# A change to a kernel

A Trainium2 kernel in Tile. Each change is traced through the code before it is run; then its result is given, and at the end why.

## The inputs

From the reference program:

~~~python
D_MODEL = 2048
BATCH = 1
SEQ = 512
DEPTH = 1
HEAD_DIM = 128
N_HEADS_A = 8
N_HEADS_B = 8
D_A = N_HEADS_A * HEAD_DIM
D_B = N_HEADS_B * HEAD_DIM
D_MIX = D_A + D_B
Q_RANK = 512
IDX_HEADS = 16
IDX_DIM = 64
TOPK_MAX = 256
N_BUCKETS = 32
MAX_DISTANCE = 128
Q_BLOCK = 128
N_GROUPS = 4
EXPERTS_PER_GROUP = 8
N_EXPERTS = N_GROUPS * EXPERTS_PER_GROUP
EXPERT_TOPK = 2
D_EXPERT = 512
MOE_BLOCK = 128
N_MOD = 6
EPS = 1e-6
IN_COLS = (Q_RANK, HEAD_DIM, HEAD_DIM, IDX_DIM, IDX_HEADS, D_B, D_B, D_B)
D_IN = sum(IN_COLS)
kernel_name = "hymba_dsa_stickbreak_hmoe_layer"
_drawn_inputs = setup_inputs
def setup_inputs(seed: int = 0) -> dict:
    key = jax.random.key(seed)
    ks = jax.random.split(key, 24)
    f = jnp.float32
    nrm = lambda k, shape, s: jax.random.normal(k, shape, f) * s
    L, D = DEPTH, D_MODEL
    return {
        "x": nrm(ks[0], (BATCH, SEQ, D), 1.0),
        "c": nrm(ks[1], (BATCH, D), 1.0),
        "w_mod": nrm(ks[2], (L, D, N_MOD * D), 0.5 * D ** -0.5),
        "b_mod": nrm(ks[3], (L, N_MOD * D), 0.02),
        "ln1_g": 1.0 + nrm(ks[4], (L, D), 0.02),
        "w_in": nrm(ks[5], (L, D, D_IN), D ** -0.5),
        "q_norm_g": 1.0 + nrm(ks[6], (L, Q_RANK), 0.02),
        "w_q_up": nrm(ks[7], (L, Q_RANK, D_A + IDX_HEADS * IDX_DIM), Q_RANK ** -0.5),
        "q_gain": 1.0 + nrm(ks[8], (L, HEAD_DIM), 0.02),
        "k_gain": 1.0 + nrm(ks[9], (L, HEAD_DIM), 0.02),
        "rel_bias": nrm(ks[10], (N_BUCKETS, N_HEADS_A), 0.5),
        "gn_a": 1.0 + nrm(ks[11], (L, D_A), 0.02),
        "gn_b": 1.0 + nrm(ks[12], (L, D_B), 0.02),
        "w_out": nrm(ks[13], (L, D_MIX, D), D_MIX ** -0.5),
        "ln2_g": 1.0 + nrm(ks[14], (L, D), 0.02),
        "router_g": nrm(ks[15], (L, D, N_GROUPS), D ** -0.5),
        "router_e": nrm(ks[16], (L, D, N_EXPERTS), D ** -0.5),
        "w_gate": nrm(ks[17], (L, N_EXPERTS, D, D_EXPERT), D ** -0.5),
        "w_up": nrm(ks[18], (L, N_EXPERTS, D, D_EXPERT), D ** -0.5),
        "w_down": nrm(ks[19], (L, N_EXPERTS, D_EXPERT, D), D_EXPERT ** -0.5),
    }
def setup_inputs(seed=0):
    import zlib
    import numpy as np
    out = dict(_drawn_inputs(seed))
    spreads = {}
    factors = {'ln1_g': 4.006,
     'q_norm_g': 4.74,
     'q_gain': 8.0,
     'k_gain': 8.0,
     'gn_a': 8.0,
     'gn_b': 7.873,
     'ln2_g': 4.507}
    for name, (base, spread) in spreads.items():
        noise = np.random.default_rng([zlib.crc32(name.encode()), seed]).standard_normal(out[name].shape)
        drawn = base * np.exp(spread * noise) if base else spread * noise
        out[name] = __import__('jax').numpy.asarray(drawn.astype(out[name].dtype))
    for name, factor in factors.items():
        out[name] = (out[name] * factor).astype(out[name].dtype)
    return out
~~~

## The kernel

This version passes the check below. Parts that the changes do not touch are left out, as marked.

~~~python
import math
from contextlib import ExitStack
import numpy as np
import concourse.bass as bass
import concourse.tile as tile
from concourse import mybir
from concourse.bass import ds
from concourse._compat import with_exitstack
F32 = mybir.dt.float32
F32R = mybir.dt.float32r
BF = mybir.dt.bfloat16
I32 = mybir.dt.int32
AF = mybir.ActivationFunctionType
OP = mybir.AluOpType
AX = mybir.AxisListType
PSUM = bass.MemoryType.PSUM
P = 128
S = 512
D = 2048
HD = 128
NA = 848
NE = 32
EPS = 1e-6
NEG = -1e30
SEL = -3e38
CAP = 64
V_SC1, V_SH1, V_SC2, V_SH2, V_LN1, V_LN2, V_C = (16 * i for i in range(7))
V_QN, V_QG, V_KG, V_GA, V_GB = 112, 116, 117, 118, 126
NV = 134
C_ID, C_US, C_CM, C_SK, C_EI, C_D8, C_D4, C_K, C_T = 0, 128, 256, 384, 400, 432, 440, 444, 508
NC_ = 516
AWAY = 4096
ORDER = ("B0", "B4", "Q2", "Q3", "Q0", "Q1", "B1", "B3", "B5")
SEGS = ("B0 B4 Q2 Q3", "Q0 Q1 B1", "B3", "B5", "O0 O1", "O2 O3 O4 O5")
MODS = (5, 7, 4, 11, 4, 30)
RATES = (1.2, 1.4, 1.1, 1.5, 0.6, 0.95, 0.2, 0.8, 0.65)
ROOM = (3, 3, 4)
PRE = 3
FAR = ("B0",)
SHARE = 6
CUT = (1280, 1280, 1536, 768)
class Lanes:
    def __init__(self, n):
        self.q, self.owed, self.k = [[] for _ in range(n)], 0.0, 0
    def add(self, lane, *gs):
        self.q[lane] += gs
    def tick(self, n=1.0):
        self.owed += n * len(self.q)
        while self.owed >= 1:
            self.owed -= 1
            q = self.q[self.k]
            self.k = (self.k + 1) % len(self.q)
            if q and next(q[0], StopIteration) is StopIteration:
                q.pop(0)
    def until(self, cond):
        while not cond():
            self.tick()
    def drain(self):
        self.until(lambda: not any(self.q))
@with_exitstack
def tile_hybrid_layer(ctx: ExitStack, tc, A, out, dbg=None):
# ... lines 62 to 65 left out
    sm = ctx.enter_context(tc.tile_pool(name="sm", bufs=1))
    big = ctx.enter_context(tc.tile_pool(name="big", bufs=23))
    ps = ctx.enter_context(tc.tile_pool(name="ps", bufs=4, space=PSUM))
    ctx.enter_context(tc.manual_schedule())
    def slot(shape, dt=F32, name="b"):
        t = big.tile(shape, dt, name=name, tag="b")
        return t
    def bank(tag, name, dt=F32):
        t = ps.tile([P, 512], dt, name=name, tag=tag)
        return t
    V, G, T, SC, Q = nc.vector, nc.gpsimd, nc.tensor, nc.scalar, nc.sync
    def act(o, i, f=AF.Copy, **kw):
        return SC.activation(o, i, f, **kw)
    def mm(o, l, r, start, stop, skip=False):
        return T.matmul(o, l, r, start=start, stop=stop, skip_group_check=skip)
    def debug(name, ap):
        if dbg is not None and name in dbg:
            G.dma_start(dbg[name], ap)
    def k2(shape, name, dt=F32):
        t = sm.tile(shape, dt, name=name, tag="k2", bufs=4)
        return t
    vecs = sm.tile([P, NV], F32, name="vecs")
    cst = sm.tile([P, NC_], F32, name="cst")
    ohd = k2([32, 384], "ohd")
    relb = sm.tile([32, 8], F32, name="relb")
    Q.dma_start(vecs, A["vecs"])
    xt = []
    def load_x(c):
        t = slot([P, 4, S], name=f"xt{c}")
        for e in range(2):
            Q.dma_start(t[:, 2 * e:2 * e + 2], xT.rearrange("(c e p j) t -> c e p j t", c=4, e=2, j=2)[c, e])
        xt.append(t)
# ... lines 98 to 101 left out
    one1 = sm.tile([P, 1], F32, name="one1")
    V.memset(one1, 1.0)
    mone1 = sm.tile([P, 1], F32, name="mone1")
    V.memset(mone1, -1.0)
    ones, mones = (t.to_broadcast([P, P]) for t in (one1, mone1))
    eps = sm.tile([P, 1], F32, name="eps")
    V.memset(eps, EPS)
    negU = sm.tile([P, P], F32, name="negU")
    cmask = cst[:, C_CM:C_CM + 128]
    ustrict = cst[:, C_US:C_US + 128]
    identb = sm.tile([P, P], BF, name="identb")
    smaskb = sm.tile([P, P], BF, name="smaskb")
    nc.scalar.preload_act_table_set("natural_log_exp_and_others")
    sil = sm.tile([P, 16], F32, name="sil")
# ... lines 116 to 119 left out
    def rstd(o, i, n):
        act(o, i, AF.Ln, scale=1.0 / n, bias=eps)
        act(o, o, AF.Exp, scale=-0.5)
        t = sm.tile(list(o.shape), F32, name="rt", tag="tmp", bufs=3)
        V.scalar_tensor_tensor(t, i, n * EPS, o, op0=OP.add, op1=OP.mult)
        V.scalar_tensor_tensor(t, t, 1.0 / n, o, op0=OP.mult, op1=OP.mult)
        V.tensor_scalar(t, t, -0.5, 1.5, op0=OP.mult, op1=OP.add)
        V.tensor_tensor(o, o, t, op=OP.mult)
# ... lines 128 to 136 left out
    CUTS = {SC2: CUT[0], SH2: CUT[1], G1: CUT[2], G2: CUT[3]}
    BCOL = 848
# ... lines 139 to 164 left out
    PIECES = tuple((256 * d, 256, 8) for d in range(8))
    items = []
    def halves(w):
        return [w] if w[0] == "A" else [w + (0,), w + (1,)]
# ... lines 169 to 177 left out
    def spread(ws, n):
        ws = [p for w in ws for p in halves(w)]
        for k, w in enumerate(ws):
            items.append(w)
            for _ in range(n * (k + 1) // len(ws) - n * k // len(ws)):
                items.append(later.pop(0))
    work = {n: [("B", int(n[1]), c) for c in range(4)] if n[0] == "B" else [("Q", int(n[1]))] for n in ORDER}
    OSEG = ((0, 0, 2), (1, 0, 2), (0, 2, 4), (1, 2, 4), (2, 0, 4), (3, 0, 4))
    work.update({f"O{k}": [("O", c, q) for q in range(a, b)] for k, (c, a, b) in enumerate(OSEG)})
    seg = [sum((work[n] for n in names.split()), []) for names in SEGS]
    for ws, n in zip(seg, MODS):
        spread(ws, n)
    n_phase1 = len(items)
    for n in range(NE // 2):
        items += [(k, 2 * n + r, c) for k in "gud" for c in range(4) for r in range(2)]
    raw, begun, n_loaded = {}, set(), 0
    def load_to(n):
        nonlocal n_loaded
        while n_loaded < min(n, len(items)):
            it = items[n_loaded]
            n_loaded += 1
            if it[0] in "BQO":
                it = it[:-1]
                if it in begun:
                    continue
                begun.add(it)
            ap, shape = src(it)
            t = slot(shape, name="w_" + "_".join(map(str, it)))
            if it[0] == "B":
                for e in range(2):
                    Q.dma_start(t[:, e], ap[:, e])
            else:
                Q.dma_start(t, ap)
            raw[it] = t
    deferred = []
    def later_run():
        for d in deferred:
            d[0] -= 1
        while deferred and deferred[0][0] <= 0:
            deferred.pop(0)[1]()
    modc = sm.tile([P, 64], F32, name="modc")
    a1, sh1, a2, sh2 = (modc[:, 16 * i:16 * i + 16] for i in range(4))
    accs, rowv = {}, {}
    def gemv(acc, w, s, cut, first):
        lo, hi = slice(0, cut), slice(cut, acc.shape[-1])
        if first:
            V.tensor_scalar(acc[:, lo], w[:, lo], s, None, op0=OP.mult)
            act(acc[:, hi], w[:, hi], AF.Identity, scale=s)
        else:
            V.scalar_tensor_tensor(acc[:, lo], w[:, lo], s, acc[:, lo], op0=OP.mult, op1=OP.add)
            act(w[:, hi], w[:, hi], AF.Identity, scale=s)
            G.tensor_tensor(acc[:, hi], acc[:, hi], w[:, hi], op=OP.add)
# ... lines 230 to 253 left out
    def first_cols(c):
        o, n, _ = PIECES[c]
        return n // 256, slice(o // 128, (o + n) // 128)
    def turned(v, c):
        pb = accs.pop((v, c))
        e, k = first_cols(c)
        row = sm.tile([P, 256 * e], F32, name="row", tag="tmp", bufs=3)
# ... lines 261 to 272 left out
    def sh1_done(c):
        pb, acc = bank("at", f"sh1{c}"), accs.pop((SH1, c))
        e, k = first_cols(c)
        l = acc.rearrange("p (m q j) -> p m j q", m=e, j=2)
        for m in range(e):
            for j in range(2):
                for q in range(4):
                    qs = slice(32 * q, 32 * q + 32)
                    mm(pb[qs, 2 * m + j:2 * m + j + 1], l[:, m, j, qs], one1, True, True)
        V.tensor_tensor(sh1[:, k], pb[:, :2 * e], vecs[:, V_SH1 + k.start:V_SH1 + k.stop], op=OP.add)
# ... lines 283 to 301 left out
    def split(src_t, shape, name):
        h, l = slot(shape, F32R, name=name + "H"), slot(shape, F32R, name=name + "L")
        act(h, src_t)
        V.tensor_tensor(l, src_t, h.bitcast(F32), op=OP.subtract)
        return h, l
    def make_h(c, j):
        if j == 0:
            hH.append(slot([P, 4, S], F32R, name=f"h{c}H"))
            hL.append(slot([P, 4, S], F32R, name=f"h{c}L"))
        k = 4 * c + j
        t, h = xt[c][:, j], hH[c][:, j]
        act(t, t, AF.Identity, scale=a1[:, k:k + 1], bias=sh1[:, k:k + 1])
        act(h, t)
        V.tensor_tensor(hL[c][:, j], t, h.bitcast(F32), op=OP.subtract)
        if j == 3:
            debug(f"hH{c}", hH[c].bitcast(F32))
            debug(f"hL{c}", hL[c].bitcast(F32))
    HL, low_eng = {}, [V]
    def w_chunk(it):
        if it[0] == "A":
            HL[it] = split(raw.pop(it), [P, 2, NA], "wa")
            return
        h = it[-1]
        w = raw.pop(it[:-1]) if h else raw[it[:-1]]
        t = slot([P, 2, 2, 512], F32R, name="hl")
        s = w[:, h] if it[0] == "B" else w[:, 2 * h:2 * h + 2]
        act(t[:, 0], s)
        low_eng[0].tensor_tensor(t[:, 1], s, t[:, 0].bitcast(F32), op=OP.subtract)
        HL[it] = (t[:, 0], t[:, 1])
    AHEAD, LAG = 3, 2
    n_done = 0
    def advance(it, lag):
        nonlocal n_done
        target = it if isinstance(it, int) else items.index(it)
        while n_done <= target:
            load_to(n_done + 1 + AHEAD)
            cur = items[n_done]
            n_done += 1
            if cur[0] == "m":
                mod_chunk(*cur[1:], lag)
            else:
                w_chunk(cur)
        load_to(n_done + AHEAD)
    rb = sm.tile([P, S], F32, name="rb", tag="rb", bufs=2)
    pss = bank("at", "xss")
    for c in range(4):
        load_x(c)
    AHEAD = 6
    load_to(6)
    for c in range(4):
        sq = slot([P, 4, S], name=f"xsq{c}")
        act(sq, xt[c], AF.Square)
        sr = sm.tile([P, S], F32, name="sqr", tag="tmp", bufs=3)
# ... lines 355 to 357 left out
    def times_rb(c, js, eng):
        for j in js:
            eng.tensor_tensor(xt[c][:, j], xt[c][:, j], rb, op=OP.mult)
# ... lines 361 to 366 left out
    b31 = sm.tile([8, 1], F32, name="b31")
# ... lines 368 to 372 left out
    dram = ctx.enter_context(tc.tile_pool(name="dram", bufs=1, space=bass.MemoryType.DRAM))
    bd = dram.tile([8, 384], F32, name="bd")
# ... lines 375 to 395 left out
    def three(o, l, r, first, last):
        mm(o, l[0], r[0], first, False, True)
        mm(o, l[0], r[1], False, False, True)
        mm(o, l[1], r[0], False, last, True)
    def add_to(o, pb, first):
        if first:
            act(o, pb)
        else:
            V.tensor_tensor(o, o, pb, op=OP.add)
    def piece(d):
# ... lines 406 to 409 left out
        A, B = ({e: HL.pop(k + (e,)) for e in es} for k in (("A", c), ("B", 2, c)))
        first, last = d == 0, d == len(PIECES) - 1
        def w(W, j, cs):
            return [t[:, j % 2, cs] for t in W[j // 2]]
        def h(j, ts=slice(0, S)):
            return hH[c][:, j, ts], hL[c][:, j, ts]
# ... lines 416 to 469 left out
    def first_main():
        for it in early:
            advance(it, 0)
            yield
        yield from range(3 - PRE)
        for h in range(2):
            advance((ORDER[0][0], int(ORDER[0][1]), 0, h), 0)
            yield
# ... lines 478 to 488 left out
    AHEAD = 3
    ksq = sm.tile([P, S], F32, name="ksq", tag="tmp", bufs=3)
    act(ksq, kp, AF.Square)
    cqH, cqL = [], []
    def chain_a():
# ... lines 494 to 501 left out
        kd = sm.tile([P, 4, 2, 64], F32, name="kd", tag="tmp", bufs=3)
# ... lines 503 to 505 left out
        rc = sm.tile([P, S], F32, name="rc", tag="rb", bufs=2)
        rk = sm.tile([P, S], F32, name="rk", tag="rb", bufs=2)
# ... lines 508 to 519 left out
        kq = sm.tile([P, 1], F32, name="kq")
# ... lines 521 to 534 left out
    rq = sm.tile([P, 2, 4, 4], F32, name="rq")
# ... lines 536 to 588 left out
    def q_norm(n):
        pq = bank("at", "qss")
        for i in range(4):
            sq = sm.tile([P, S], F32, name="qsq", tag="tmp", bufs=3)
            act(sq, qa[n][:, i], AF.Square)
            yield
            for tt in range(4):
                mm(pq[:, 4 * i + tt:4 * i + tt + 1], sq[:, 128 * tt:128 * tt + 128], one1, True, True)
        rstd(rq[:, n], pq[:, :16].rearrange("p (i t) -> p i t", i=4), HD)
        yield
        rq_done[n] = True
# ... lines 600 to 602 left out
    def index(i):
        W = 128 * (i + 1)
# ... lines 605 to 607 left out
        for hh in range(16):
# ... lines 609 to 612 left out
            rt = sm.tile([P, S], F32, name="rt", tag="tmp", bufs=3)
# ... lines 614 to 618 left out
    def topk(i):
        while not indexed[i]:
            yield
        W = 128 * (i + 1)
        acc = sel[i]
        for r in range(16):
            m8 = sm.tile([P, 8], F32, name="m8", tag="m8", bufs=2)
# ... lines 626 to 631 left out
    def dsa(i, hp):
        W = 128 * (i + 1)
# ... lines 634 to 639 left out
        nm = sm.tile([P, 6], F32, name="nm", tag="nm", bufs=2)
# ... lines 641 to 718 left out
    def stick_pv(h, buf):
# ... lines 720 to 728 left out
        else:
            t = sm.tile([P, S], F32, name="sqt", tag="tmp", bufs=3)
# ... lines 731 to 736 left out
    def room():
        return ROOM[0] if len(todo) > 4 else ROOM[1] if dsa_left[0] else ROOM[2] if h_left[0] > 2 else 5
    def sticks(left=0):
        while stick_left[0] > left:
            if weighed and vb_done[weighed[0][0] // 4]:
                yield from stick_pv(*weighed.pop(0))
            elif len(todo) > left and opened[0] < room() and kb_done[todo[0] // 4] and qb_done[todo[0] // 4]:
                yield from stick(todo.pop(0))
            else:
                yield
    stick_left = [8]
    oS = {}
    def norm_o(n, o, gn):
        while (dsa_left, stick_left)[n][0]:
            yield
        if n == 0:
            ss = [k2([P, S], "ssa")]
            act(ss[0], o[0][:, 0], AF.Square)
            for h in range(1, 8):
                sq = sm.tile([P, S], F32, name="osq", tag="tmp", bufs=3)
                act(sq, o[h // 4][:, h % 4], AF.Square)
                G.tensor_tensor(ss[0], ss[0], sq, op=OP.add)
                yield
        else:
            ss = ssb[:1]
            V.tensor_tensor(ss[0], ssb[0], ssb[1], op=OP.add)
        yield
        pb = bank("at", f"on{n}")
        for g, sq in enumerate(ss):
            mm(pb, ones, sq, g == 0, g == len(ss) - 1)
        r = sm.tile([P, S], F32, name=f"ro{n}", tag="rb", bufs=2)
        yield
        rstd(r, pb, 1024)
        yield
        for g in range(2):
            while not h_left[0] <= 2:
                yield
            h, l = (slot([P, 4, S], F32R, name=f"o{n}{g}{z}") for z in "HL")
            for hh in range(5):
                if hh < 4:
                    k = gn + 4 * g + hh
                    V.scalar_tensor_tensor(o[g][:, hh], o[g][:, hh], vecs[:, k:k + 1], r, op0=OP.mult, op1=OP.mult)
                    act(h[:, hh], o[g][:, hh])
                if hh:
                    i = hh - 1
                    V.tensor_tensor(l[:, i], o[g][:, i], h[:, i].bitcast(F32), op=OP.subtract)
                    if i % 2:
                        yield
            oS[n, g] = h, l
            debug(f"o{n}{g}", o[g])
    h_left = [4]
    lanes = Lanes(4)
    main = []
    for n in ORDER:
        main += [(n[0], int(n[1])) + (c, h) if n[0] == "B" else (n[0], int(n[1]), h)
                 for c in range(4 if n[0] == "B" else 1) for h in range(2)]
    def steps(name, rate):
        for it in (it for it in main if it[0] + str(it[1]) == name):
            advance(it, LAG)
            nx = main.index(it) + (2 if name in FAR else 1)
            if nx < len(main):
                advance(main[nx], LAG)
            for _ in (main_b if it[0] == "B" else main_q)(*it[1:]):
                lanes.tick(rate)
            later_run()
    lanes.add(0, chain_a())
    lanes.add(1, make_tb())
    steps("B0", 0.5)
    lanes.drain()
    lanes.add(2, sticks(4))
    lanes.add(3, sticks(4))
    steps("B4", RATES[0])
    steps("Q2", RATES[0])
    steps("Q3", RATES[0])
    low_eng[0] = G
    lanes.add(0, index(1), index(2), index(3), sticks())
    lanes.add(1, topk(1), topk(2), topk(3), norm_o(0, qa, V_GA))
    steps("Q0", RATES[1])
    steps("Q1", RATES[1])
    lanes.add(2, *(dsa(i, hp) for i in range(4) for hp in (0, 2)), sticks())
    lanes.add(3, *(dsa(i, hp) for i in range(4) for hp in (1, 3)), sticks(), norm_o(1, qb, V_GB))
    steps("B1", RATES[2])
    steps("B3", RATES[3])
    low_eng[0] = V
    steps("B5", RATES[4])
    lanes.until(lambda: (0, 1) in oS)
    x_v = x.rearrange("(t p) d -> p t d", p=P)
    out_v = out.rearrange("(t p) d -> p t d", p=P)
    x1 = []
    ssx = sm.tile([P, 4, 4], F32, name="ssx")
    Rs = slot([P, 2, 16, 36], name="router")
    R0, R3 = Rs[:, 0], Rs[:, 1]
    G.dma_start(R0, A["router"].rearrange("p (j n) -> p j n", j=16))
    rowb = sm.tile([P, 36], F32, name="rowb")
    rt = [None]
    oneb = sm.tile([P, 1], BF, name="oneb")
    tokv = sm.tile([P, 4, 5], BF, name="tokv")
    def router_b():
        V.tensor_copy(identb, ustrict)
        V.tensor_copy(oneb, one1)
        V.tensor_copy(tokv[:, :, 0:2].rearrange("p t n -> p n t"),
                      cst[:, C_T:C_T + 8].rearrange("p (n t) -> p n t", n=2))
        pb = bank("at", "rowb")
        for j in range(16):
            mm(pb[:, :36], sh2[:, j:j + 1].to_broadcast([P, P]), R0[:, j], j == 0, j == 15)
        V.tensor_copy(rowb, pb[:, :36])
    def router_w():
        V.tensor_tensor(R3, R0, a2[:, :, None].to_broadcast([P, 16, 36]), op=OP.mult)
        rt[0] = bank("at", "router")
    def main_o(c, q, h, start, stop):
        wH, wL = HL.pop(("O", c, q, h))
        if start:
            mbanks["b"] = [bank("mm", f"O{c}{i}") for i in range(4)]
        if q == 0 and h == 0:
            xc = slot([P, 4, 512], name=f"x1_{c}")
            Q.dma_start(xc, x_v[:, :, 512 * c:512 * c + 512])
            x1.append(xc)
        pm = mbanks["b"]
        oH, oL = oS[q // 2, q % 2]
        for t in range(4):
            ts = slice(128 * t, 128 * t + 128)
            for jj in range(2):
                j = 2 * h + jj
                first, last = start and jj == 0, stop and jj == 1
                mm(pm[t], oH[:, j, ts], wH[:, jj], first, False)
                mm(pm[t], oH[:, j, ts], wL[:, jj], False, False)
                mm(pm[t], oL[:, j, ts], wH[:, jj], False, last)
            if (c, q, h) == (3, 3, 1):
                add_up(c, t, pm, V)
                keep(c, t)
                if t:
                    turn(c, t - 1)
                if t > 1:
                    route(c, t - 2)
            yield
        if stop:
            if c == 3:
                turn(c, 3)
                route(c, 2)
                route(c, 3)
                V.tensor_reduce(rs, ssx, axis=AX.X, op=OP.add)
                rstd(r2, rs, D)
            while len(deferred) > (2 if c == 3 else 0):
                later_run()
            if c < 3:
                for t in range(4):
                    add_up(c, t, pm, G)
                if q == 3:
                    keep(c)
                    lanes.add(0, resid(c))
    r2, rs = (sm.tile([P, 4], F32, name=n) for n in ("r2", "rs"))
    x1T = {}
    def add_up(c, t, pm, eng):
        tmp = sm.tile([P, S], F32, name="mix", tag="tmp", bufs=3)
        V.tensor_tensor(tmp, pm[t], rowv[G1][:, 512 * c:512 * c + 512], op=OP.mult)
        eng.tensor_tensor(x1[c][:, t], x1[c][:, t], tmp, op=OP.add)
    x1d = dram.tile([S, D], F32, name="x1d")
    def keep(c, t=None):
        ts = slice(0, 4) if t is None else slice(t, t + 1)
        G.dma_start(x1d.rearrange("(t p) d -> p t d", p=P)[:, ts, 512 * c:512 * c + 512], x1[c][:, ts])
    def turn(c, t):
        pt = bank("at", "x1t")
        for j in range(4):
            T.transpose(pt[:, 128 * j:128 * j + 128], x1[c][:, t].rearrange("p (k j) -> p j k", j=4)[:, j], ident)
        x1T[t] = sm.tile([P, S], F32, name="x1T", tag="rb", bufs=2)
        jk = sm.tile([P, S], F32, name="jk", tag="tmp", bufs=3)
        if (c, t) == (3, 3):
            act(jk, x1[c][:, t], AF.Square, accum_out=ssx[:, t, c:c + 1])
            act(x1T[t], pt)
        else:
            act(x1T[t], pt)
            act(jk, x1[c][:, t], AF.Square, accum_out=ssx[:, t, c:c + 1])
    def route(c, t):
        for j in range(4):
            mm(rt[0][:, 36 * t:36 * t + 36], x1T[t][:, 128 * j:128 * j + 128], R3[:, 4 * c + j],
               c == 0 and t == 0 and j == 0, c == 3 and t == 3 and j == 3, True)
    def resid(c):
        if c == 0:
            router_w()
        if c == 2:
            router_b()
        for t in range(5):
            if t < 4:
                turn(c, t)
            if t:
                route(c, t - 1)
            yield
        debug(f"x1_{c}", x1[c])
    seg_of = {("O", c, q, h): k for k, (c, a, b) in enumerate(OSEG) for q in range(a, b) for h in range(2)}
    main_os = list(seg_of)
    ends = {("O", c, b - 1, 1) for c, a, b in OSEG}
    starts = {("O", c, a, 0) for c, a, b in OSEG}
    for k, it in enumerate(main_os):
        if it == ("O", 0, 2, 0):
            lanes.until(lambda: (1, 1) in oS)
        if k == len(main_os) - 1:
            advance(n_phase1 - 1, 1)
            lanes.drain()
            xg = [slot([P, D], name="xg0")]
            G.memset(xg[0], 0.0)
        advance(main_os[min(k + 1, len(main_os) - 1)], LAG)
        for _ in main_o(*it[1:], it in starts, it in ends):
            lanes.tick(RATES[5 + min(seg_of[it], 3)])
        if k < len(main_os) - 1:
            later_run()
    lanes.drain()
    load_to(n_phase1 + 16)
    def st(shape, name):
        return sm.tile(shape, F32, name=name)
    lgt = k2([P, 4, 36], "lgt")
    V.tensor_tensor(lgt, rt[0][:, :144].rearrange("p (t e) -> p t e", t=4), r2[:, :, None].to_broadcast([P, 4, 36]),
                    op=OP.mult)
    V.tensor_tensor(lgt, lgt, rowb[:, None, :].to_broadcast([P, 4, 36]), op=OP.add)
    debug("lgt", lgt)
    gl, le = lgt[:, :, 0:4], lgt[:, :, 4:36].rearrange("p t (g e) -> p t g e", g=4)
    scratch, used = k2([P, 512], "scratch"), [0]
    def part(shape):
        n, o = math.prod(shape[1:]), used[0]
        used[0] += n
        v = scratch[:, o:o + n]
        return v if len(shape) == 2 else v.rearrange("p (a b) -> p a b", a=shape[1])
    def bc(v, n):
        return v[:, :, None].to_broadcast([P, 4, n])
    def exps(o, i, m, n, name):
        z = part([P, 4])
        V.tensor_tensor(o, i, bc(m, n), op=OP.subtract)
        act(o, o, AF.Exp)
        V.tensor_reduce(z, o, axis=AX.X, op=OP.add)
        V.reciprocal(z, z)
        return z
    def first_max(oh, m, i, order, n, name):
        V.reduce_max(out=m, in_=i, axis=AX.X)
        V.tensor_tensor(oh, i, bc(m, n), op=OP.is_equal)
        V.tensor_tensor(oh, oh, order[:, None, :].to_broadcast([P, 4, n]), op=OP.mult)
        w = part([P, 4])
        V.reduce_max(out=w, in_=oh, axis=AX.X)
        V.tensor_tensor(oh, oh, bc(w, n), op=OP.is_equal)
    slotk = cst[:, C_SK:C_SK + 16]
    pg, ohg, mg = part([P, 4, 4]), part([P, 4, 4]), part([P, 4])
    d4, d8 = cst[:, C_D4:C_D4 + 4], cst[:, C_D8:C_D8 + 8]
    first_max(ohg, mg, gl, d4, 4, "fmg")
    tmp = sm.tile([P, 4, 4, 8], F32, name="lsel", tag="tmp", bufs=3)
    V.tensor_tensor(tmp, le, ohg[:, :, :, None].to_broadcast([P, 4, 4, 8]), op=OP.mult)
    l8, p8 = part([P, 4, 8]), part([P, 4, 8])
    V.tensor_reduce(l8, tmp.rearrange("p t g e -> p t e g"), axis=AX.X, op=OP.add)
    oh1, oh2, m1, m2 = part([P, 4, 8]), part([P, 4, 8]), part([P, 4]), part([P, 4])
    first_max(oh1, m1, l8, d8, 8, "fm1")
    V.scalar_tensor_tensor(p8, oh1, NEG, l8, op0=OP.mult, op1=OP.add)
    first_max(oh2, m2, p8, d8, 8, "fm2")
    ohu = part([P, 4, 8])
    V.tensor_tensor(ohu, oh1, oh2, op=OP.add)
    M, Mu = k2([P, 2, 4, 32], "M"), sm.tile([P, 4, 32], BF, name="Mu")
    def spread_out(o, oh):
        V.tensor_tensor(o.rearrange("p t (g e) -> p t g e", g=4), ohg[:, :, :, None].to_broadcast([P, 4, 4, 8]),
                        oh[:, :, None, :].to_broadcast([P, 4, 4, 8]), op=OP.mult)
    spread_out(Mu, ohu)
    pp = bank("at", "pos")
    mm(pp[:, :128], identb, Mu.rearrange("p t e -> p (t e)"), True, False, True)
    for u in range(4):
        mm(pp[:, 32 * u + 32:160], oneb.to_broadcast([P, P]), Mu[:, u:u + 1].to_broadcast([P, 4 - u, 32]), False, u == 3,
           True)
    pos = pp[:, :128].rearrange("p (t e) -> p t e", t=4)
    ra, rb_ = part([P, 4]), part([P, 4])
    V.tensor_copy(tokv[:, :, 2], r2)
    V.tensor_tensor(ra, r2, tokv[:, :, 2], op=OP.subtract)
    V.tensor_copy(tokv[:, :, 3], ra)
    V.tensor_tensor(rb_, ra, tokv[:, :, 3], op=OP.subtract)
    V.tensor_copy(tokv[:, :, 4], rb_)
    pm0 = part([P, 4, 2])
    V.scalar_tensor_tensor(pm0, Mu[:, :, 0:2], float(-AWAY), pos[:, :, 0:2], op0=OP.mult, op1=OP.add)
    ohk = sm.tile([P, 4, 2, 64], BF, name="ohk", tag="tmp", bufs=3)
    V.tensor_tensor(ohk, cst[:, None, None, C_K:C_K + 64].to_broadcast([P, 4, 2, 64]),
                    pm0[:, :, :, None].to_broadcast([P, 4, 2, 64]), op=OP.is_equal)
    pf = bank("at", "first")
    for t in range(4):
        mm(pf[:, 0:5], ohk[:, t].rearrange("p e k -> p (e k)"), tokv[:, t], t == 0, t == 3)
    f5, g0 = st([P, 5], "f5"), sm.tile([P, 6], F32, name="gs", tag="gs", bufs=3)
    gi0 = sm.tile([P, 2], I32, name="gi0")
    V.tensor_copy(f5, pf[:, 0:5])
    for k in range(2):
        V.scalar_tensor_tensor(g0[:, k:k + 1], f5[:, 0:1], 2.0 * AWAY + k, f5[:, 1:2], op0=OP.add, op1=OP.add)
    V.tensor_copy(gi0, g0[:, 0:2])
    HALF = D // 2
    for k in range(2):
        G.indirect_dma_start(xg[0][:, HALF * k:HALF * k + HALF], None, x1d.rearrange("t (k n) -> (t k) n", k=2),
                             bass.IndirectOffsetOnAxis(ap=gi0[:, k:k + 1], axis=0), bounds_check=2 * S - 1,
                             oob_is_err=False)
    V.tensor_tensor(g0[:, 2:3], f5[:, 2:3], f5[:, 3:4], op=OP.add)
    V.tensor_tensor(g0[:, 2:3], g0[:, 2:3], f5[:, 4:5], op=OP.add)
    while deferred:
        later_run()
    for i, oh in enumerate((oh1, oh2)):
        spread_out(M[:, i], oh)
    posE = sm.tile([P, 4, 32], F32, name="posE", tag="tmp", bufs=3)
    V.tensor_tensor(posE, pos,
                    cst[:, None, C_EI:C_EI + 32].to_broadcast([P, 4, 32]), op=OP.add)
    key = st([P, 2, 4], "key")
    for i in range(2):
        kt = sm.tile([P, 4, 32], F32, name="kt", tag="tmp", bufs=3)
        V.tensor_tensor(kt, M[:, i], posE, op=OP.mult)
        V.tensor_reduce(key[:, i], kt, axis=AX.X, op=OP.add)
    cnt = st([P, 32], "cnt")
    V.tensor_copy(cnt, pp[:, 128:160])
    def make_row(dst, col):
        pb = bank("at", "rows")
        for t in range(4):
            mm(pb[:, 128 * t:128 * t + 128], col[:, t:t + 1].to_broadcast([P, P]), ident, True, True)
        act(dst, pb)
    zg, gt = exps(pg, gl, mg, 4, "zg"), st([P, 2, 4], "gt")
    z8, p2 = exps(p8, l8, m1, 8, "z8"), part([P, 4])
    V.tensor_tensor(p8, p8, oh2, op=OP.mult)
    V.tensor_reduce(p2, p8, axis=AX.X, op=OP.add)
    V.tensor_tensor(p2, p2, z8, op=OP.mult)
    den = part([P, 4])
    V.tensor_tensor(den, z8, p2, op=OP.add)
    V.reciprocal(den, den)
    V.tensor_tensor(den, den, zg, op=OP.mult)
    V.tensor_tensor(gt[:, 0], z8, den, op=OP.mult)
    V.tensor_tensor(gt[:, 1], p2, den, op=OP.mult)
    debug("key", key)
    debug("gt", gt)
    def match(sk):
        oT = k2([P, S], "oT", F32R)
        t1 = sm.tile([P, S], F32, name="t1", tag="tmp", bufs=3)
        V.tensor_scalar(t1, rows[:, 0], sk, None, op0=OP.is_equal)
        V.scalar_tensor_tensor(oT, rows[:, 1], sk, t1, op0=OP.is_equal, op1=OP.add)
        return oT
    def find(sk, xs):
        oT = match(sk)
        g = sm.tile([P, 6], F32, name="gs", tag="gs", bufs=3)
        gi = sm.tile([P, 1], I32, name="gi", tag="gi", bufs=3)
        t2 = sm.tile([P, S], F32, name="t2", tag="tmp", bufs=3)
        V.scalar_tensor_tensor(t2, oT.bitcast(F32), 1.0, toki, op0=OP.mult, op1=OP.mult, accum_out=g[:, 0:1])
        V.tensor_scalar(g[:, 1:2], g[:, 0:1], float(AWAY), None, op0=OP.add)
        V.tensor_copy(gi, g[:, 1:2])
        G.indirect_dma_start(xs, None, x1d[:, :], bass.IndirectOffsetOnAxis(ap=gi[:, 0:1], axis=0),
                             bounds_check=S - 1, oob_is_err=False)
        t3 = sm.tile([P, S], F32, name="t3", tag="tmp", bufs=3)
        V.scalar_tensor_tensor(t3, oT.bitcast(F32), 1.0, rrow, op0=OP.mult, op1=OP.mult, accum_out=g[:, 2:3])
        return oT, g
    def gates(sk, g):
        for i in range(2):
            t2 = sm.tile([P, S], F32, name="t2", tag="tmp", bufs=3)
            V.scalar_tensor_tensor(t2, rows[:, i], sk, rows[:, 2 + i], op0=OP.is_equal, op1=OP.mult,
                                   accum_out=g[:, 3 + i:4 + i])
        V.tensor_tensor(g[:, 5:6], g[:, 3:4], g[:, 4:5], op=OP.add)
        return g[:, 5:6]
    def normed(xs, g, cs=slice(0, D)):
        V.tensor_scalar(xs[:, cs], xs[:, cs], g[:, 2:3], None, op0=OP.mult)
    def turn_x(xe, xs, c, dve=0):
        pb = bank("at", "ga")
        for j in range(4):
            T.transpose(pb[:, 128 * j:128 * j + 128],
                        xs[:, 512 * c:512 * c + 512].rearrange("p (k j) -> p j k", j=4)[:, j], ident)
        for j in range(4):
            k = 4 * c + j
            if j >= 4 - dve:
                V.tensor_scalar(xe[:, k], pb[:, 128 * j:128 * j + 128], a2[:, k:k + 1], sh2[:, k:k + 1],
                                op0=OP.mult, op1=OP.add)
            else:
                act(xe[:, k], pb[:, 128 * j:128 * j + 128], AF.Identity, bias=sh2[:, k:k + 1], scale=a2[:, k:k + 1])
    acc = x1
    def gated(y, g, yH, yL, q):
        cs = slice(512 * q, 512 * q + 512)
        yt = sm.tile([P, S], F32, name="yt", tag="tmp", bufs=3)
        V.scalar_tensor_tensor(yt, y, g, rowv[G2][:, cs], op0=OP.mult, op1=OP.mult)
        act(yH[:, cs], yt)
        V.tensor_tensor(yL[:, cs], yt, yH[:, cs].bitcast(F32), op=OP.subtract)
    def combine(oT, yH, yL, q, t, tag="at"):
        pb = bank(tag, "cb")
        cs = slice(512 * q, 512 * q + 512)
        ts = slice(128 * t, 128 * t + 128)
        mm(pb, oT[:, ts], yH[:, cs], True, False)
        mm(pb, oT[:, ts], yL[:, cs], False, True)
        return lambda: V.tensor_tensor(acc[q][:, t], pb, acc[q][:, t], op=OP.add)
    def add_pair(oT, yH, yL):
        for q in range(4):
            for f in [combine(oT, yH, yL, q, t, "mm") for t in range(4)]:
                f()
            yield
    def last_pair(oT, yH, yL):
        for q in range(4):
            for t in range(4):
                combine(oT, yH, yL, q, t)()
                if t % 2:
                    Q.dma_start(out_v[:, t - 1:t + 1, 512 * q:512 * q + 512], acc[q][:, t - 1:t + 1])
                yield
    AH = 12
    base = n_phase1
    def need(i, k, e, c):
        load_to(base + i + 1 + AH)
        return raw.pop((k, e, c))
    def flat(g):
        for _ in g:
            pass
    def gate_fn(pb):
        sg = sm.tile([P, S], F32, name="sg", tag="rb", bufs=2)
        act(sg, pb, AF.Silu)
        return sg
    def hidden(sg, pb):
        u = sm.tile([P, S], F32, name="u", tag="rb", bufs=2)
        V.tensor_tensor(u, sg, pb, op=OP.mult)
        return u
    def hidden_t(u):
        pt = bank("at", "uT")
        for f in range(4):
            T.transpose(pt[:, 128 * f:128 * f + 128], u[:, 128 * f:128 * f + 128], ident)
        uT = k2([P, S], "uT")
        act(uT, pt)
        return uT
    def down(py, uT, f, ws):
        for r in range(2):
            hs = slice(64 * r, 64 * r + 64)
            mm(py[hs], uT[:, 128 * f + 64 * r:128 * f + 64 * r + 64], ws[r], f == 0, f == 3, True)
    xe = slot([P, 16, P], name="xe")
    g = g0
    for c in range(4):
        normed(xg[0], g, slice(512 * c, 512 * c + 512))
        turn_x(xe, xg[0], c, 2)
    token_rows = []
    def make_rows():
        rows, more = slot([P, 4, S], name="rows"), slot([P, 2, S], name="more")
        G.dma_start(more[:, 1], A["toki"])
        make_row(rows[:, 0], key[:, 0])
        make_row(rows[:, 1], key[:, 1])
        make_row(more[:, 0], r2)
        make_row(rows[:, 2], gt[:, 0])
        make_row(rows[:, 3], gt[:, 1])
        xg.append(slot([P, D], name="xg1"))
        G.memset(xg[1], 0.0)
        return rows, more[:, 0], more[:, 1]
    done = iter(())
    NP = NE // 2
    for n in range(NP):
        pgu = []
        i = 24 * n
        last = n == NP - 1
        for k in "gu":
            po = bank("at", k)
            pgu.append(po)
            for c in range(4):
                if (k, c) == ("g", 0 if n else 2):
                    if n == 0:
                        rows, rrow, toki = make_rows()
                        oT = match(slotk[:, 0:1])
                    gate = gates(slotk[:, n:n + 1], g)
                    if not last:
                        after = find(slotk[:, n + 1:n + 2], xg[(n + 1) % 2])
                ws = [need(i + r, k, 2 * n + r, c) for r in range(2)]
                i += 2
                for j in range(4):
                    for r in range(2):
                        hs = slice(64 * r, 64 * r + 64)
                        mm(po[hs], xe[:, 4 * c + j, hs], ws[r][:, j], c == 0 and j == 0, c == 3 and j == 3, True)
                if (k, c) in (("g", 2), ("u", 1)):
                    next(done, None)
            if k == "g":
                sg = gate_fn(po)
        u = hidden(sg, pgu[1])
        next(done, None)
        uT = hidden_t(u)
        next(done, None)
        flat(done)
        if not last:
            normed(xg[(n + 1) % 2], after[1])
            xe = slot([P, 16, P], name="xe")
        py = [bank("mm", f"y{q}") for q in range(4)]
        if last:
            yH, yL = slot([P, D], F32R, name="yH"), slot([P, D], F32R, name="yL")
            done = last_pair(oT, yH, yL)
        for f in range(4):
            ws = [need(i + r, "d", 2 * n + r, f) for r in range(2)]
            i += 2
            if last:
                for k in range(4):
                    down(py[f], uT, k, [w[:, k] for w in ws])
                gated(py[f], gate, yH, yL, f)
                for _ in range(4 if f else 0):
                    next(done)
                continue
            for q in range(4):
                down(py[q], uT, f, [w[:, 512 * q:512 * q + 512] for w in ws])
                if q % 2 and f < 2:
                    turn_x(xe, xg[(n + 1) % 2], 2 * f + q // 2)
        if last:
            break
        yH, yL = slot([P, D], F32R, name="yH"), slot([P, D], F32R, name="yL")
        for q in range(4):
            gated(py[q], gate, yH, yL, q)
        done = add_pair(oT, yH, yL)
        oT, g = after
    flat(done)
    nbk = st([P, 32], "nbk")
    V.tensor_scalar(nbk, cnt, float(CAP), None, op0=OP.is_gt)
    for b in range(1, 4):
        V.scalar_tensor_tensor(nbk, cnt, float(CAP + 128 * b), nbk, op0=OP.is_gt, op1=OP.add)
    tot = st([P, 1], "tot")
    toti = sm.tile([P, 1], I32, name="toti")
    V.tensor_reduce(tot, nbk, axis=AX.X, op=OP.add)
    V.tensor_copy(toti, tot)
    reg = nc.values_load(toti[0:1, 0:1], min_val=0, max_val=16,
                         skip_runtime_bounds_check_because="1024 assignments fill under 16 such blocks")
    with tc.If(reg > 0):
        ov = k2([P, 512], "ov")
        end = ov[:, 0:64].rearrange("p (i e) -> p i e", i=2)
        j32, ohe, pc = ov[:, 64:96], ov[:, 96:128], ov[:, 256:257]
        V.tensor_scalar(pc, slotk[:, 0:1], 512.0, -448.0, op0=OP.is_ge, op1=OP.mult)
        V.tensor_tensor(pc, pc, slotk[:, 0:1], op=OP.add)
        V.tensor_copy(end[:, 0], nbk)
        for i in range(5):
            k, a, b = 1 << i, end[:, i % 2], end[:, (i + 1) % 2]
            V.tensor_copy(b[:, :k], a[:, :k])
            V.tensor_tensor(b[:, k:], a[:, k:], a[:, :32 - k], op=OP.add)
        end = end[:, 1]
        num = ov[:, 257:258]
        V.memset(num, 0.0)
        with tc.For_i(0, reg, 1):
            oc = ov[:, 264:272]
            ei = sm.tile([P, 1], I32, name="ei")
            V.tensor_scalar(j32, end, num, None, op0=OP.is_le)
            V.tensor_reduce(oc[:, 0:1], j32, axis=AX.X, op=OP.add)
            V.tensor_copy(ei, oc[:, 0:1])
            V.tensor_scalar(oc[:, 1:2], oc[:, 0:1], 512.0, None, op0=OP.mult)
            V.tensor_scalar(ohe, cst[:, C_EI:C_EI + 32], oc[:, 1:2], None, op0=OP.is_equal)
            V.tensor_tensor(j32, end, nbk, op=OP.subtract)
            V.tensor_tensor(j32, j32, ohe, op=OP.mult)
            V.tensor_reduce(oc[:, 2:3], j32, axis=AX.X, op=OP.add)
            V.tensor_tensor(oc[:, 3:4], num, oc[:, 2:3], op=OP.subtract)
            V.tensor_scalar(oc[:, 3:4], oc[:, 3:4], 128.0, float(CAP), op0=OP.mult, op1=OP.add)
            V.tensor_tensor(oc[:, 3:4], oc[:, 3:4], oc[:, 1:2], op=OP.add)
            V.tensor_tensor(oc[:, 4:5], oc[:, 3:4], pc, op=OP.add)
            er = nc.values_load(ei[0:1, 0:1], engines=[mybir.EngineType.SP], min_val=0, max_val=NE - 1,
                                skip_runtime_bounds_check_because="a count of experts that end before a block")
            oT, g = find(oc[:, 4:5], xg[0])
            g = (g, gates(oc[:, 4:5], g))
            normed(xg[0], g[0])
            xo = slot([P, 16, P], name="xo")
            for c in range(4):
                turn_x(xo, xg[0], c)
            pgu = [bank("at", f"go{i}") for i in range(2)]
            for pk, wv in zip(pgu, (w_g_v, w_u_v)):
                for c in range(4):
                    w = slot([P, 4, 512], name="wo")
                    Q.dma_start(w, wv[ds(er, 1), c].rearrange("a p j f -> p (a j) f"))
                    for j in range(4):
                        mm(pk, xo[:, 4 * c + j], w[:, j], c == 0 and j == 0, c == 3 and j == 3)
            uT = hidden_t(hidden(gate_fn(pgu[0]), pgu[1]))
            py = [bank("mm", f"yo{i}") for i in range(4)]
            for f in range(4):
                w = slot([P, D], name="wo")
                Q.dma_start(w, w_d_v[ds(er, 1), f].rearrange("a p d -> p (a d)"))
                for q in range(4):
                    mm(py[q], uT[:, 128 * f:128 * f + 128], w[:, 512 * q:512 * q + 512], f == 0, f == 3)
            yH, yL = slot([P, D], F32R, name="yH"), slot([P, D], F32R, name="yL")
            for q in range(4):
                gated(py[q], g[1], yH, yL, q)
            for q in range(4):
                for t in range(4):
                    combine(oT, yH, yL, q, t)()
            V.tensor_scalar(num, num, 1.0, None, op0=OP.add)
        for q in range(4):
            Q.dma_start(out_v[:, :, 512 * q:512 * q + 512], acc[q])
_CST = None
def _constants():
    p = np.arange(128)
    cst = np.zeros((128, NC_), np.float32)
    cst[:, C_ID:C_ID + 128] = np.eye(128)
    cst[:, C_CM:C_CM + 128] = np.where(p[None, :] > p[:, None], NEG, 0.0)
    cst[:, C_US:C_US + 128] = (p[:, None] < p[None, :])
    key = (p // 64) * 512 + p % 64
    cst[:, C_SK:C_SK + 16] = key[:, None] + 1024 * np.arange(16)[None, :]
    cst[:, C_EI:C_EI + 32] = 512 * np.arange(32)[None, :]
    cst[:, C_D8:C_D8 + 8] = np.arange(8, 0, -1)[None, :]
    cst[:, C_D4:C_D4 + 4] = np.arange(4, 0, -1)[None, :]
    cst[:, C_K:C_K + 64] = np.arange(64)[None, :] - AWAY
    cst[:, C_T:C_T + 4] = 2 * p[:, None]
    cst[:, C_T + 4:C_T + 8] = 256 * np.arange(4)[None, :] - 2 * AWAY
    flip = (p[:, None] + p[None, :] == 127).astype(np.float32)
    d = 255 - np.arange(384)
    dd = np.maximum(d, 1).astype(np.float32)
    large = 16 + (np.log(dd / np.float32(16)) / np.float32(math.log(8)) * 16).astype(np.int32)
    b = np.where(d < 16, d, np.minimum(large, 31))
    ohd = ((b[None, :] == np.arange(32)[:, None]) & (d >= 0)[None, :]).astype(np.float32)
    return cst, ohd, flip
def _prepare(inputs):
    f = lambda n: np.asarray(inputs[n])
    fold = lambda v: v.reshape(4, 128, 4, -1).transpose(1, 0, 2, 3).reshape(128, -1)
    fold8 = lambda v: v.reshape(8, 128, 2).transpose(1, 0, 2).reshape(128, -1)
# ... lines 1325 to 1331 left out
    a = {
# ... lines 1333 to 1336 left out
        "toki": np.tile(np.arange(512, dtype=np.float32) - AWAY, (128, 1)),
    }
    return {k: np.ascontiguousarray(v) for k, v in a.items()}
def kernel(**inputs):
    import concourse.bacc as bacc
    from concourse.bass_utils import run_bass_kernel_spmd
    arrays = _prepare(inputs)
    nc = bacc.Bacc("TRN2", target_bir_lowering=False, num_devices=1)
    aps = {n: nc.dram_tensor(f"in_{n}", a.shape, mybir.dt.from_np(a.dtype), kind="ExternalInput").ap()
           for n, a in arrays.items()}
    o = nc.dram_tensor("out_0_dram", (512, 2048), F32, kind="ExternalOutput").ap()
    with tile.TileContext(nc) as tc:
        tile_hybrid_layer(tc, aps, o)
    r = run_bass_kernel_spmd(nc, [{f"in_{n}": a for n, a in arrays.items()}], core_ids=[0])
    return r.results[0]["out_0_dram"].reshape(1, 512, 2048)
~~~

## The check

Each version is built for the chip and then run in the instruction-level simulator with its race detector on. The run must end, and the outputs must be finite and agree with the reference within bounds. A version can fail by a data race, a semaphore race, a deadlock, NaN or inf, wrong values, a read of memory that it has not written, or a refusal by the build. The simulator fills memory that was never written with NaN and refuses most reads of bytes that still belong to an earlier tile. Tile gives a tile its slot at its first write; tiles of one tag take their slots in the order in which the code first writes them, while other ready work may be reordered; a deadlock over slots is found when the kernel is built.

## Change 1, to the kernel above

~~~diff
--- before.py
+++ after.py
@@ -1121,7 +1121,7 @@
                 if t % 2:
                     Q.dma_start(out_v[:, t - 1:t + 1, 512 * q:512 * q + 512], acc[q][:, t - 1:t + 1])
                 yield
-    AH = 12
+    AH = 15
     base = n_phase1
     def need(i, k, e, c):
         load_to(base + i + 1 + AH)
~~~

### Trace

1. The diff has one hunk: `AH = 12` becomes `AH = 15`. It alters only `load_to(base + i + 1 + AH)` in `need`, so expert weights are loaded up to three items earlier. Each load takes a slot of tag "b" in pool `big` (`bufs=23`). No shape, bank, semaphore index or operand changes. `src` and the `mod_*` helpers are partly left out.

2. Can a wrong item be read? `raw[it] = t` is keyed by item, `raw.pop((k, e, c))` takes the same key, and `min(n, len(items))` stops at the end of the list. More prefetch changes no key, so values do not change. In the last pair the clamp only ends loading sooner.

3. Is there more SBUF? `slot` tiles share 23 slots whatever AH is, so no bytes are added. The question becomes whether slot waits can close a cycle. Slots go out in the order of first writes, so a tile waiting for a slot holds back every later "b" tile.

4. State before the pairs: `load_to(n_phase1 + 16)` gives items 0..15, 16 slots. Also live are `x1` (4), `xg[0]` (1) and `rowv[G2]`. The lines that create rowv are left out. `gated` reads all 2048 columns of it, 8 KiB per partition, which fits a "b" tile; the 23 slots take 184 KiB of about 208 KiB, and k2, tmp and rb take another 18 KiB, so it has no place in `sm`. That makes 22 tiles, and `xe` makes 23. This point is the same for both versions.

5. Pair n = 0, k = "g", c = 0 and 1, by hand. Old: `need(3)` loads to 3+1+12 = 16, nothing new. New: `need(1)` loads to 17, `need(2)` to 18, `need(3)` to 19, so items 16, 17 and 18 are first written here. With 23 slots full, do these wait for ever? The c = 0 matmuls need only items 0, 1 and `xe`, all held; they run and free two slots, and c = 1 frees items 2 and 3. These loads proceed.

6. At c = 2, `make_rows()` comes before `need(4)`. Old live tiles: items 4..15 (12), x1 4, xg0, G2, xe = 19; then `more`, `rows`, `xg1` make 22. It fits without waiting. New live tiles: items 4..18 (15) plus the same 7 = 22. `G.dma_start(more[:, 1], A["toki"])` takes the 23rd. `rows`, first written by the `act(dst, pb)` of `make_row(rows[:, 0], ...)`, must wait for a release.

7. Which of the 23 can be released without `rows`? x1, xg0, G2, xe and `more` are used later. Items 6..18 are used after items 4 and 5. The only early candidates are items 4 and 5, read by the c = 2 matmuls, which follow all of `make_rows` in the TensorE stream. Can TensorE reach them?

8. `make_row` calls `bank("at", "rows")` five times; tag "at" has 4 banks, one held by `po` of "g". The first three calls fill the other three. Their evacuations are all `act(dst, pb)` on ScalarE. The first writes `rows[:, 0]` and waits for the slot. The third, into `more[:, 0]`, has its slot but stands behind it in ScalarE's written order. So no bank comes back, and the fourth call's matmuls on TensorE have no bank.

9. Could the c = 2 matmuls pass the blocked fourth call? The Trainium skill's TensorE page allows only LDWEIGHTS to be pulled ahead; MATMULs stay in program order. The kernel enters `tc.manual_schedule()`, which indicates the written order per engine, though Tile could otherwise move ready work. In written order the cycle is: `rows` waits for item 4 or 5, their matmuls wait behind the fourth `make_row`, that waits for a bank, and the bank waits for the act that writes `rows`.

10. Steady pair, briefly: at `yH`/`yL`, items 24..38 (15) plus x1 4, xg 2, G2, rows, more, xe = 25 tiles. Does that lock as well? The next pair's c = 0..2 matmuls need neither yH nor yL, since `next(done, None)` comes after c = 2. They free six items, so this wait ends. `xe` of the next pair waits only on d items, which are consumed without it. The overflow block runs after all items are used.

11. Weighing: values, bounds and SBUF size are untouched. The fault met first is the cycle at `make_rows` in pair 0, where the old count of 22 becomes 25 against 23 slots. It is certain if TensorE keeps the written order, and avoidable only if the scheduler lifts the c = 2 matmuls over the blocked ones. The forecast is a deadlock over slots, found at the build.

Verdict before the run: it deadlocks (chance of passing: 24 in 100).

### Result

The version deadlocked.

~~~text
DeadlockException: Deadlock detected!
Tile rows_6591 (needed by I-6592, InstMatmult from kernel.py::80) is waiting for a slot of tag 'at' of pool 'ps' (bufs=4); all of that tag's slots are held by g_6547, rows_6573, rows_6579, rows_6585.
Tile rows_6570 (needed by I-6578, InstActivation from kernel.py::78) is waiting for a slot of tag 'b' of pool 'big' (bufs=23); all of that tag's slots are held by accv5_5692, more_6571, w_d_0_0_6548, w_d_0_1_6560, w_d_1_0_6558, w_g_0_2_6385, w_g_0_3_6389, w_g_1_2_6387, w_g_1_3_6391, w_u_0_0_6393, w_u_0_1_6397, w_u_0_2_6401, w_u_0_3_6405, w_u_1_0_6395, w_u_1_1_6399, w_u_1_2_6403, w_u_1_3_6407, x1_0_4794, x1_1_5006, x1_2_5543, x1_3_5963, xe_6506, xg0_6275.
If the tiles on a line above must be live at the same time, raise bufs= for their tag or give some of them another tag.
  line 1348, in kernel: with tile.TileContext(nc) as tc:
~~~

## Trying a fix

Steps 6 to 9 found this: rows_6591 is the fourth make_row's bank, rows_6570 the slot tile behind I-6578; w_d_0_0, w_d_1_0 and w_d_0_1 are items 16 to 18. Repair: need must add no load before make_rows, since items 0 to 15 are already loaded.

~~~diff
--- before.py
+++ after.py
@@ -1125,5 +1125,6 @@
     base = n_phase1
     def need(i, k, e, c):
-        load_to(base + i + 1 + AH)
+        if i > 3:
+            load_to(base + i + 1 + AH)
         return raw.pop((k, e, c))
     def flat(g):
~~~

At make_rows items 4 to 15 and seven others leave 19 tiles; more, rows and xg1 make 22 of 23. AH stays 15 from need(4) on. New risk: the steady pair. yH and yL bring 27 tiles, but six items can go first; the next xe brings 27 too, but eight d items can go without it. Both waits should end, so a pass is likely. Chance of passing: 88 in 100.

The patched version passed the check.

The run confirms that without loads from the first four `need` calls the build and check pass; it did not run on a chip. The patch cures the fault for the check, giving up three early loads in pair 0. The repair's "must add no load" is too strict: by its own 22 of 23, one more load fits. The forecast's counts of 27 are counts the run did not print.

## Why change 1 failed

The case is decided by one rule: a wait for a slot ends only if some holder of that tag can be released without the waiting tile. The message shows two such waits, each with its list of holders. Before the change, `load_to(n_phase1 + 16)` already covered every load that `need` asked for ahead of `make_rows`, so once the c = 0 and c = 1 matmuls had released items 0 to 3, `more`, `rows` and `xg1` fitted with one slot spare, and the `act` into `rows` did not need items 4 or 5 to be released.

On a chip. The build stops while the instructions are being ordered, so no program exists and nothing reaches a chip.

The trace in hindsight. The forecast was right. Steps 6 to 8 decided it, and both lists in the message bear them out. Step 4 placed `rowv[G2]` in `big` with its creating lines left out; `accv5` among the holders supports that as the likely tile. Step 9 rested on a reading of `manual_schedule()`, and step 11 left open that the c = 2 matmuls could be lifted over the blocked ones; the result settles that they were not. Step 10 counted 25 before `yH` and `yL` are added. The patched version keeps `AH = 15` from `need(4)` on and passed, which bears out that those waits end.

To carry over. When a prefetch depth over a shared slot tag is raised, count the live tiles at each point where a new tile is first written. Where the count exceeds the slots, check whether enough holders can be released without that write. Here the next release lay behind TensorE work that itself waited, through a full PSUM tag, for that write.
